# A change to a kernel

A Trainium2 kernel in raw Bass. Each change is traced through the code before it is run; then its result is given, and at the end why.

## The inputs

From the reference program:

~~~python
D_MODEL = 1024
BATCH = 1
SEQ = 256
DEPTH = 2
MEM_LEN = 256
BRANCH_W = D_MODEL
NH_M = 4
DV_M = BRANCH_W // NH_M
DQK_M = DV_M // 2
MLSTM_CHUNK = 64
CONV_K = 4
SGU_GROUPS = 4
SGU_CHUNK = 128
D_SGU = BRANCH_W
NH_X = 4
DH_X = BRANCH_W // NH_X
N_BRANCH = 3
DFF = 256 * ((8 * D_MODEL // 3 + 255) // 256)
N_NORMS = 7
EPS = 1e-6
NEG_INIT = -1e30
W_IN_SIZES = (2 * NH_M * DQK_M, NH_M * DV_M, NH_M * DV_M, NH_M, NH_M, D_SGU, D_SGU, NH_X * DH_X, N_BRANCH * BRANCH_W)
W_IN_COLS = sum(W_IN_SIZES)
GRID_W = 64
CTX_LEN = 256
NORM_EPS = 1e-6
FFN_DIM = 4 * D_MODEL
HEAD_DIM = 64
RWKV_DIM = D_MODEL // 2
RWKV_HEADS = RWKV_DIM // HEAD_DIM
DECAY_LORA = 64
AAA_LORA = 64
GATE_LORA = 128
RWKV_COLS = 3 * RWKV_DIM + DECAY_LORA + AAA_LORA + GATE_LORA
RWKV_GN_EPS = 64e-5
DIFF_V = 2 * HEAD_DIM
DIFF_HEADS = (D_MODEL // 2) // DIFF_V
DIFF_QK = DIFF_HEADS * 2 * HEAD_DIM
DIFF_COLS = 2 * DIFF_QK + DIFF_HEADS * DIFF_V
HYB_IN = RWKV_COLS + DIFF_COLS
Q_BLOCK = 128
def setup_inputs(seed=0):
    out = dict(first_inputs(seed))
    for name, value in second_inputs(seed + 1).items():
        if name != "x":
            out[name + "_2"] = value
    return out
def setup_inputs(seed=0):
    import zlib
    import numpy as np
    out = dict(_drawn_inputs(seed))
    spreads = {}
    factors = {'b_i': 8.0, 'norm_f_g_2': 3.006}
    for name, (base, spread) in spreads.items():
        noise = np.random.default_rng([zlib.crc32(name.encode()), seed]).standard_normal(out[name].shape)
        drawn = base * np.exp(spread * noise) if base else spread * noise
        out[name] = jnp.asarray(drawn.astype(out[name].dtype))
    for name, factor in factors.items():
        out[name] = (out[name] * factor).astype(out[name].dtype)
    return out
~~~

## The kernel

This version passes the check below. Parts that the changes do not touch are left out, as marked.

~~~python
import itertools
import math
from contextlib import ExitStack
import concourse.bass as bass
import numpy as np
from concourse import mybir
F32 = mybir.dt.float32
F32R = mybir.dt.float32r
ALU = mybir.AluOpType
ACT = mybir.ActivationFunctionType
AX = mybir.AxisListType.X
P = 128
# ... lines 13 to 28 left out
        self.block, self.nc = c.block, c.nc
        self.steps_done = c.ctx.enter_context(c.nc.semaphore(name))
# ... lines 31 to 33 left out
class Core:
    def __init__(self, nc, block, ctx):
        self.nc, self.block, self.ctx = nc, block, ctx
        self.steps_done = ctx.enter_context(nc.semaphore("steps_done"))
# ... lines 38 to 64 left out
        self.ps = ctx.enter_context(nc.psum_tensor("banks", [P, 8, BANK], F32))
# ... lines 66 to 128 left out
        at = self.steps
# ... lines 130 to 159 left out
    def split_input(self, x, hi, lo):
        at, made = self.steps, self.inputs_split
        pieces = [slice(k, k + KD // 4) for k in range(0, KD, KD // 4)]
        @self.block.scalar
        def _(s):
            s.wait_ge(self.steps_done, at)
            for piece in pieces:
                s.activation(hi[:, piece, :], x[:, piece, :], ACT.Copy).then_inc(self.input_hi_made, 1)
# ... lines 168 to 194 left out
    def hi_unit(self, s, u, chunk, unit, x=None):
        s.wait_ge(self.raw_arrived[u], chunk * 16 + 16)
        s.wait_ge(self.multiplied, unit + u + 1)
        last = s.activation(self.w_hi[:, u % 2, :], self.raw[:, u, :], ACT.Copy)
        if x is not None:
            last = s.activation(self.stage_hi(u, x), x, ACT.Copy)
# ... lines 201 to 203 left out
        last = v.tensor_tensor(self.w_lo[:, u % 2, :], self.raw[:, u, :], self.w_hi[:, u % 2, :].bitcast(F32),
                               ALU.subtract)
# ... lines 206 to 212 left out
    def split_unit(self, source, shape, x=None):
# ... lines 214 to 220 left out
        def _(s):
# ... lines 222 to 224 left out
            last = s.activation(hi, raw, ACT.Copy)
            if x is not None:
                last = s.activation(self.staged[:, n % RING, 0:1, :], x, ACT.Copy)
# ... lines 228 to 245 left out
    def gemm(self, count, source, shape, product, take_scalar, take_vector, after_scalar=False,
             finish=None, more=False, hold=None, tiles_made=None):
        nc, at, g0 = self.nc, self.steps, self.taken
        ahead, left, h0 = self.units_ahead, self.left_to_empty, self.next_half
        c0, m0 = self.chunks, self.chunks * UNITS
        pairs = (count - 1) // 2 if count >= 5 and not finish else 0
# ... lines 252 to 279 left out
        def _(pe):
# ... lines 281 to 291 left out
            if pairs:
                with pe.Fori(0, pairs) as i:
                    multiply(i * 2 + 1, 1)
                    multiply(i * 2 + 2, 0)
            for chunk in range(1 + 2 * pairs, count):
                multiply(chunk, chunk % 2)
        @self.block.scalar
        def _(s):
# ... lines 300 to 309 left out
            if pairs:
                with s.Fori(0, pairs) as i:
                    split_and_empty(i * 2 + 1, 1)
                    split_and_empty(i * 2 + 2, 0)
            for chunk in range(1 + 2 * pairs, count):
# ... lines 315 to 318 left out
        def _(v):
# ... lines 320 to 331 left out
            if pairs:
                with v.Fori(0, pairs) as i:
                    split_and_empty(i * 2 + 1, 1)
                    split_and_empty(i * 2 + 2, 0)
            for chunk in range(1 + 2 * pairs, count):
# ... lines 337 to 365 left out
    def gemm_token_major(self, tiles, count, source, width, take_scalar, take_vector, after_scalar=False,
                         more=False, hold=None, tiles_made=None):
# ... lines 368 to 392 left out
        nc, at = self.nc, self.steps
# ... lines 394 to 478 left out
    def take_rows(self, out, tiles):
        ps = self.ps
        @self.block.scalar
        def _(s):
            s.wait_ge(self.steps_done, self.steps)
            for t in range(tiles):
                last = s.activation(out[:, t, 0:BANK], ps[:, 2 * t, :], ACT.Copy)
# ... lines 486 to 493 left out
    def transposes(self, quads):
        ident, ps = self.ident, self.ps
        batches = [quads[n:n + 4] for n in range(0, len(quads), 4)]
        def banks_of(n, which):
            for b, (srcs, dst) in enumerate(batches[n]):
                if b % 2 == which:
                    m = srcs[0].shape[-1]
                    yield ps[0:m, n % 2 * 4 + b, 0:len(srcs) * P].rearrange("p (j t) -> p j t", t=P), dst
        for n in range(len(batches) + 1):
# ... lines 503 to 513 left out
            if n:
                @self.block.scalar
                def _(s):
                    s.wait_ge(self.steps_done, at)
                    for src, dst in banks_of(n - 1, 0):
                        last = s.activation(dst, src, ACT.Copy)
# ... lines 520 to 532 left out
    def input_from(self, x, hi, lo, tiles):
        self.split_first_weights()
        at, t0, made, ident = self.steps, self.inputs_transposed, self.inputs_split, self.ident
# ... lines 536 to 548 left out
        def _(s):
            s.wait_ge(self.steps_done, at)
            for n, (t, k) in enumerate(quads):
                s.wait_ge(self.input_transposed, t0 + n + 1)
                s.activation(place(hi, t, k), bank(n), ACT.Copy).then_inc(self.input_hi_made, 1)
# ... lines 554 to 684 left out
    c.after = c.sb("mask_row_after_column", [P, NT, SEQ])
# ... lines 686 to 724 left out
def copy_halves(c, dst):
    def scalar(i, half, s):
        last = None
        for n in dst.scalar:
            last = s.activation(dst.place(i, n), dst.bank(half * 4 + n), ACT.Copy)
        return last
    def vector(i, half, v):
        last = None
# ... lines 733 to 737 left out
    def __init__(self, c, place, banks, width=BANK):
# ... lines 739 to 741 left out
        self.bank = lambda b: c.ps[:, b, 0:width]
def token_copies(c, dst, tiles, width=BANK):
# ... lines 744 to 747 left out
        self.behind, self.parts, self.part = behind, parts, 0
# ... lines 749 to 752 left out
        self.emitted, self.numbers, self.banks = False, {}, None
class Stream:
# ... lines 755 to 813 left out
    def take(self, stretch):
        c, part = self.c, stretch.part
# ... lines 816 to 828 left out
        def _(v):
# ... lines 830 to 832 left out
            which = (part,) if stretch.parts > 1 else ()
            last = stretch.take_vector(v, stretch.banks, *which) if stretch.take_vector else None
# ... lines 835 to 902 left out
        for half in range(2) if u < full else (u % 2,):
# ... lines 904 to 960 left out
    for t, ch in enumerate(c.tile):
# ... lines 962 to 970 left out
    for t, ch in enumerate(c.tile):
# ... lines 972 to 980 left out
    for t, ch in enumerate(c.tile):
# ... lines 982 to 990 left out
    for t, ch in enumerate(c.tile):
        feature_major(c, ch, c.y[:, t, :], x, t, 2 * t)
    stream.split_ahead(3)
def feature_major(c, ch, y, x, t, banks):
# ... lines 995 to 999 left out
    for q in range(2):
# ... lines 1001 to 1010 left out
        def _(s):
            s.wait_ge(ch.turned, ch.turns + q + 1)
            s.activation(place(hi, q), bank(q), ACT.Copy).then_inc(ch.hi_made, 1)
# ... lines 1014 to 1068 left out
    ch = c.side
# ... lines 1070 to 1109 left out
    ch = c.side
# ... lines 1111 to 1133 left out
def mlstm(c, qk_t, v_tok, og, gates, lf, out, temps, stretches):
    heads, dv = 4, 256
    scale = float(P) ** -0.5
    ch, ps, sm = c.side, c.ps, c.small
# ... lines 1138 to 1157 left out
    def bank(first, h, cut=SEQ):
# ... lines 1159 to 1184 left out
    for t in range(NT):
# ... lines 1186 to 1232 left out
        def _(s):
            s.wait_ge(ch.steps_done, ch.steps)
            s.activation(s_t[:, 0:2, 0:n], four(4, n)[:, 0:2, :], ACT.Copy).then_inc(ch.steps_done, 1)
# ... lines 1236 to 1263 left out
        yield from group_norms(ch, [bank(6, h) for h in range(heads)], [y[:, h, :] for h in range(heads)], stats, mv,
                               rs, d2)
# ... lines 1266 to 1321 left out
    ch, ps, sm = c.side, c.ps, c.small
# ... lines 1323 to 1367 left out
def memory_attention(c, q_t, k_t, v_tok, out, p, p_t, stretch):
    heads, dh = 4, 256
    scale = float(dh) ** -0.5
    ch, ps = c.side, c.ps
# ... lines 1372 to 1376 left out
    for t in range(NT):
# ... lines 1378 to 1425 left out
        def _(s):
            s.wait_ge(ch.steps_done, ch.steps)
            s.activation(p_t[:, 0:2, :], four(6)[:, 0:2, :], ACT.Copy).then_inc(ch.steps_done, 1)
# ... lines 1429 to 1460 left out
def first_block(c, a):
# ... lines 1462 to 1505 left out
        ch, m = c.side, c.mod_pieces
        u, area = m % UNITS, m // UNITS - c.mod_groups
        slot = cols(z, c.mods_at[m], 2, BANK)
        bank, columns = 6 + area // 2, slice(area % 2 * SEQ, (area % 2 + 1) * SEQ)
# ... lines 1510 to 1522 left out
    def modulation_sums():
        ch, first, pieces = c.side, c.mod_groups, c.mod_pieces
# ... lines 1525 to 1529 left out
        def _(s):
            s.wait_ge(c.mods_multiplied, pieces)
            s.wait_ge(ch.steps_done, ch.steps)
            for i in range(count):
                last = s.activation(mod_rows[:, i, :], c.ps[:, 6 + i // 2, i % 2 * SEQ:(i % 2 + 1) * SEQ], ACT.Copy)
# ... lines 1535 to 1591 left out
        ch = c.side
# ... lines 1593 to 1613 left out
        ch = c.side
# ... lines 1615 to 1624 left out
    def feed_forward_streams(layer, which):
        w_gu, w_down = a["w_ffn_gu"][layer, which], a["w_ffn_down"][layer, which]
# ... lines 1627 to 1657 left out
        ch = c.side
# ... lines 1659 to 1703 left out
        ch = c.side
# ... lines 1705 to 1781 left out
    def mixing_stretches(layer, st, side):
# ... lines 1783 to 1788 left out
        def features_by(dst):
            def scalar(s, banks):
                return s.activation(dst, bank_features(c, banks), ACT.Copy)
# ... lines 1792 to 1796 left out
        def eight(s, banks):
            return s.activation(if_rows, c.ps[0:8, banks, 0:SEQ], ACT.Copy)
# ... lines 1799 to 1807 left out
        out += [rows_of(D, i, v_tok, ACT.Copy) for i in range(2)]
# ... lines 1809 to 1818 left out
        out += [Stretch(token_units(w_mkv, D + i * BANK), from_memory[1],
                        rows_by(v_mem[:, :, i * BANK:(i + 1) * BANK], ACT.Copy)) for i in range(2)]
        st["kv"] = out[-1]
        def gate(which, i):
            at = (2 * which + i) % 4
            def scalar(s, banks):
                if which == 2:
                    s.wait_ge(c.taken_by_vector, st[f"merge 0 {i}"].taken)
                return s.activation(gates[:, at, :, :], c.ps[:, banks:banks + 2, :], ACT.Sigmoid)
            return Stretch(token_units(w_in, 6 * D + 8 + which * D + i * BANK), token, scalar)
        def merge(which, i):
            gate = gates[:, (2 * which + i) % 4, :, :]
            total = merged[:, :, i * BANK:(i + 1) * BANK]
            def vector(v, banks):
                if which == 0:
# ... lines 1834 to 1838 left out
            def ready():
                name = ("y_m", "y_s", "y_x")[which]
# ... lines 1841 to 1845 left out
            return Stretch(token_units(w_branch[which], i * BANK), tokens_times(c, (more_in, more_in, x_in)[which]),
                           None, vector, ready=ready if i == 0 else None)
        out += [gate(which, i) for which in range(2) for i in range(2)]
        for which in range(3):
            if which == 1:
                out += [gate(2, i) for i in range(2)]
                st["gates"] = out[-1]
            out += [merge(which, i) for i in range(2)]
            for i in range(2):
                st[f"merge {which} {i}"] = out[i - 2]
            st[f"merge {which}"] = out[-1]
# ... lines 1857 to 1923 left out
        last = layer == DEPTH - 1
        columns = itertools.chain(modulation_sums(), modulation_groups(3, 0 if last else MOD_SLOTS + 3))
# ... lines 1926 to 1938 left out
HEADS, HD = 8, 64
# ... lines 1940 to 1962 left out
def shape_constants():
# ... lines 1964 to 1974 left out
    blockwise = np.concatenate([np.stack(merges, 1)[0:P // 2, :, 0:P // 2]] * 2, 0)
    tok = np.arange(SEQ)
    inv = np.float32(10000.0) ** (-np.arange(0, 32, 2, dtype=np.float32) / np.float32(32))
    row = (tok // 64).astype(np.float32)[:, None] * inv
    col = (tok % 64).astype(np.float32)[:, None] * inv
# ... lines 1980 to 1982 left out
    return {
        "pick": ((j % STRIP == t[:, 0:4] % 2) & (j // STRIP % 2 == t[:, 0:4] // 2)).reshape(P, 2, 2).astype(np.float32),
        "shifts": np.stack([shift, from_next, from_before], 1).astype(np.float32),
        "sums": np.stack([sum_forward, sum_backward, strictly_before, halves], 1).astype(np.float32),
        "blockwise": blockwise.astype(np.float32),
# ... lines 1988 to 2011 left out
def modulated_input(c, layer, which, tiles, y, hi, lo, stream=None):
    chains, ps = c.rows_chains[:tiles], c.ps
    ss = cols(c.small, 0, ROWS)
    xs = [(c.h, c.hc)[t // NT][:, t % NT, :] for t in range(tiles)]
    shift, scale = (c.mods[:, layer, (3 * which + n) * KD:(3 * which + n + 1) * KD, :] for n in range(2))
# ... lines 2017 to 2062 left out
    def parts(t, ch):
        tokens = slice(t * P, (t + 1) * P)
        @ch.block.scalar
        def _(s):
            s.wait_ge(ch.steps_done, ch.steps)
            s.activation(hi[:, :, tokens], features(t), ACT.Copy).then_inc(ch.steps_done, 1)
# ... lines 2069 to 2096 left out
class Gate:
# ... lines 2098 to 2108 left out
    def spread(self, banks, free):
# ... lines 2110 to 2122 left out
        def _(s):
            for seq in range(self.seqs):
                s.wait_ge(c.gates_multiplied, multiplied + seq + 1)
                s.activation(two_halves(self.dst[:, seq, :]), c.ps[:, banks + 2 * seq:banks + 2 * seq + 2, :],
                             ACT.Copy).then_inc(c.gates_spread, 1)
# ... lines 2128 to 2134 left out
    for t, ch in enumerate(c.rows_chains[:tiles]):
# ... lines 2136 to 2154 left out
class Mixing:
    def __init__(self, c, a):
# ... lines 2157 to 2162 left out
        self.blockwise = cols(c.arena, CONTEXT, 9, HD)
# ... lines 2164 to 2166 left out
        self.sums = c.future[:, :, :].rearrange("p a (b t) -> p (a b) t", t=P)
# ... lines 2168 to 2181 left out
        c.load(self.blockwise, a["blockwise"])
        c.load(self.sums, a["sums"])
# ... lines 2184 to 2193 left out
def mixed_tokens(c, m, ch, attended):
    ps, rows, quarter = c.ps, m.rows, Q_AT // 4
# ... lines 2196 to 2229 left out
        two = slice(seq * NT, (seq + 1) * NT)
# ... lines 2231 to 2256 left out
        for bank, src in ((0, low), (1, gd)):
# ... lines 2258 to 2268 left out
    def _(s):
        s.wait_ge(ch.steps_done, ch.steps)
        s.activation(m.low_t.rearrange("p a t -> p (a t)"), ps[:, 0, :], ACT.Copy).then_inc(ch.steps_done, 1)
# ... lines 2272 to 2304 left out
    def _(s):
# ... lines 2306 to 2308 left out
        s.activation(gates, ps[:, 0:4, :], ACT.Copy).then_inc(ch.steps_done, 1)
# ... lines 2310 to 2312 left out
def differential_attention(c, m, n, ch, attended):
    scale = HD ** -0.5
    ps, small, x_t = c.ps, c.small, cols_of(c.x_t)
    first_bank = 4 + 2 * n
# ... lines 2317 to 2322 left out
    at = 128 + 8 * n
# ... lines 2324 to 2358 left out
    def turned(srcs, dst):
        @ch.block.tensor
        def _(pe):
            pe.wait_ge(ch.steps_done, ch.steps)
            for t, src in enumerate(srcs):
                for i in range(4):
                    last = pe.transpose(ps[:, first_bank + t, i * P:(i + 1) * P], src[:, i * P:(i + 1) * P],
# ... lines 2366 to 2370 left out
        def _(s):
            s.wait_ge(ch.steps_done, ch.steps)
            s.activation(dst[:, :, 0:P], ps[:, first_bank, :].rearrange("p (i t) -> p i t", t=P),
                         ACT.Copy).then_inc(ch.steps_done, 1)
        @ch.block.vector
        def _(v):
            v.wait_ge(ch.steps_done, ch.steps)
            v.tensor_copy(dst[:, :, P:2 * P],
                          ps[:, first_bank + 1, :].rearrange("p (i t) -> p i t", t=P)).then_inc(ch.steps_done, 1)
# ... lines 2380 to 2383 left out
    for t in range(NT):
# ... lines 2385 to 2388 left out
        def _(s):
            s.wait_ge(ch.steps_done, ch.steps)
            s.activation(sw[:, :, 0, :], x[:, :, 1, :], ACT.Copy)
            s.activation(sw[:, :, 1, :], x[:, :, 0, :], ACT.Copy).then_inc(ch.steps_done, 1)
# ... lines 2393 to 2419 left out
    for tile in range(ROWS):
        for h in (2 * n, 2 * n + 1):
# ... lines 2422 to 2425 left out
            banks = ps[:, first_bank:first_bank + 2, 0:width]
            out = q[:, tile, h * P:(h + 1) * P]
            @ch.block.tensor
            def _(pe):
                pe.wait_ge(ch.steps_done, ch.steps)
                for i, (left, right) in enumerate(((qr_t, kr_t), (qp_t, kc_t)) if main else ((qc_t, kc_t),)):
                    for b in range(2):
                        half = slice(b * HD, (b + 1) * HD)
                        last = pe.matmul(ps[:, first_bank + b, i * SEQ:(i + 1) * SEQ], left[half, h, tokens],
# ... lines 2435 to 2480 left out
            def _(pe):
                pe.wait_ge(ch.steps_done, ch.steps)
                for j in range(keys):
                    last = pe.transpose(ps[:, first_bank, j * P:(j + 1) * P], p_all[:, 0, j * P:(j + 1) * P],
# ... lines 2485 to 2489 left out
            def _(s):
                s.wait_ge(ch.steps_done, ch.steps)
                s.activation(p_t[:, 0:keys, :], ps[:, first_bank, 0:width].rearrange("p (j t) -> p j t", t=P),
                             ACT.Copy).then_inc(ch.steps_done, 1)
# ... lines 2494 to 2496 left out
            def _(pe):
                pe.wait_ge(ch.steps_done, ch.steps)
                for j in range(keys):
                    last = pe.matmul(ps[:, first_bank + 1, 0:P], p_t[:, j, :],
# ... lines 2501 to 2505 left out
            def _(v):
                v.wait_ge(ch.steps_done, ch.steps)
                v.tensor_scalar(out, ps[:, first_bank + 1, 0:P], ratio[:, 0:1], None,
# ... lines 2509 to 2571 left out
def delta_rule_output(c, m, tile, ch, bonus, gain, shift, params, ready):
# ... lines 2573 to 2575 left out
    mine = bonus[:, 0, tile, :]
# ... lines 2577 to 2580 left out
    def _(v):
# ... lines 2582 to 2586 left out
        v.tensor_tensor(mine, mine, bonus[:, 1, tile, :], ALU.add).then_inc(ch.steps_done, 1)
# ... lines 2588 to 2590 left out
    def _(v):
        v.wait_ge(ch.steps_done, ch.steps)
        v.tensor_scalar(mean, mean, 1.0 / HD, None, ALU.mult)
        v.tensor_scalar(mine, mine, 0.5, None, ALU.mult).then_inc(ch.steps_done, 1)
# ... lines 2595 to 2621 left out
    def _(s):
        s.wait_ge(ch.steps_done, ch.steps)
        s.activation(ss, ss, ACT.Sqrt).then_inc(ch.steps_done, 1)
    @ch.block.vector
    def _(v):
        v.wait_ge(ch.steps_done, ch.steps)
        v.tensor_tensor(heads_of(square), heads_of(v_tok), over_width(mine), ALU.mult).then_inc(ch.steps_done, 1)
    ch.steps += 2
    yield
    @ch.block.vector
    def _(v):
        v.wait_ge(ch.steps_done, ch.steps)
        v.reciprocal(ss, ss)
        v.tensor_tensor(square, square, shift, ALU.add).then_inc(ch.steps_done, 1)
    ch.steps += 1
    yield
    @ch.block.vector
    def _(v):
        v.wait_ge(ch.steps_done, ch.steps)
        v.tensor_tensor(y_h, y_h, over_width(ss), ALU.mult).then_inc(ch.steps_done, 1)
    ch.steps += 1
    yield
    @ch.block.vector
    def _(v):
        v.wait_ge(ch.steps_done, ch.steps)
        v.tensor_tensor(y, y, gain, ALU.mult).then_inc(ch.steps_done, 1)
    ch.steps += 1
    yield
    @ch.block.vector
    def _(v):
        v.wait_ge(ch.steps_done, ch.steps)
        v.tensor_tensor(y, y, square, ALU.add).then_inc(ch.steps_done, 1)
    ch.steps += 1
    yield
    @ch.block.vector
    def _(v):
        v.wait_ge(ch.steps_done, ch.steps)
        v.tensor_tensor(y, y, g, ALU.mult).then_inc(ch.steps_done, 1)
    ch.steps += 1
    yield
def hybrid_mixer(c, a, out):
    m = Mixing(c, a)
    rows, ps, small, w = m.rows, c.ps, c.small, c.work
    c.gemm_token_major(range(ROWS), 6, column_chunks(a["hy_w_in_2"][0], 0), BANK,
                       *token_copies(c, rows, range(ROWS)), more=True, tiles_made=c.tiles_made)
    n = HYB - 6 * BANK
    c.gemm_token_major(range(ROWS), 1, column_chunks(a["hy_w_in_2"][0], 6 * BANK, n), n,
                       *token_copies(c, rows[:, :, 6 * BANK:], range(ROWS), n))
    c.loaded()
    kk, y_all, low_t, up, state, blockwise, sums = m.kk, m.y_all, m.low_t, m.up, m.state, m.blockwise, m.sums
    w0, a0, k_a, r_k = m.w0, m.a0, m.k_a, m.r_k
    r, k, v_tok = (rows[:, :, n * RW:(n + 1) * RW] for n in range(3))
    half_heads = HEADS // 2
    pairs = half_heads // 2
    half_width = half_heads * HD
    rate = math.exp(-0.5)
    bonus = cols(small, 32, 2, ROWS, HEADS)
    x_t = cols_of(c.x_t)
    pieces = [cols(w, 7168 + 512 * n, 512) for n in range(9)] + [m.k_k]
    pieces += [c.spare_lo[:, n * 512:(n + 1) * 512] for n in range(4)]
    pieces += [cols(x_t, 512 * n, 512) for n in range(8)]
    pieces += [c.raw[:, n // 2, n % 2 * 512:n % 2 * 512 + 512] for n in range(8)]
    gain, shift = pieces[28:30]
    def by_heads(x):
        return x.rearrange("p (h t) -> p h t", t=P)
    def by_bank(x):
        return x.rearrange("p (b i t) -> p b i t", b=2, i=pairs)
    def over_heads(mask):
        return mask.unsqueeze(1).unsqueeze(1).broadcast_to([P, 2, pairs, HD])
    def block(x, b, h):
        return x[b * HD:(b + 1) * HD, h % 2, h // 2, :]
    blocks = [(b ^ turn, 2 * i + b) for i in range(pairs) for turn in range(2) for b in range(2)]
    class Group:
        def __init__(self, d, q):
            self.d, self.q, n = d, q, 2 * d + q
            self.chain, self.pooled, self.pools = c.scans[n], c.pooled[n], 0
            self.columns = slice(half_width * q, half_width * (q + 1))
            self.first_bank = 2 * n
            mine = pieces[7 * n:7 * n + 7]
            self.alpha, self.rho = mine[0][:, 0:256], mine[0][:, 256:512]
            self.beta, self.kappa = mine[1][:, 0:256], mine[1][:, 256:512]
            self.turned_ar, self.turned_bk = mine[2], mine[3]
            self.level, self.half = (by_bank(mine[0][:, 256 * m:256 * m + 256]) for m in range(2))
            self.both_inverses = mine[4].rearrange("p (b m) -> p b m", b=2)
            self.inv, self.inv_t = (self.both_inverses[:, :, P * m:P * m + P].rearrange("p b (i t) -> p b i t", i=pairs)
                                    for m in range(2))
            self.whole_inv_t = by_heads(mine[5])
            self.lower, self.corner = (by_bank(mine[6][:, 256 * m:256 * m + 256]) for m in range(2))
            at = 1792 * n
            self.sig_w, self.sig_a, self.kks, self.kmod, self.e_in, self.e_out, self.part = (
                cols(w, at + 256 * m, 256) for m in range(7))
            self.sigs = cols(w, at, 512)
            self.g1_t, self.g2_t, self.g3_t = (cols(w, at + 512 * m, half_heads, P) for m in range(3))
            self.r, self.u = self.part, mine[3][:, 0:256]
            self.ends = cols(small, 96 + 4 * n, pairs, 2)
            self.state = state[:, d, pairs * q:pairs * (q + 1), :]
        def bank(self, n, first=0, width=BANK, parts=P):
            return ps[0:parts, self.first_bank + n, first:first + width]
        def both(self, first, width):
            return ps[:, self.first_bank:self.first_bank + 2, first:first + pairs * width].rearrange(
                "p b (i t) -> p i b t", t=width)
        def by_banks(self, first):
            return ps[:, self.first_bank:self.first_bank + 2, first:first + pairs * HD].rearrange(
                "p b (i t) -> p b i t", t=HD)
        def of_block(self, b, h, first):
            at = first + h // 2 * HD
            return ps[b * HD:(b + 1) * HD, self.first_bank + h % 2, at:at + HD]
        def row(self, turned, which, h):
            b = h % 2 * HD
            return turned[b:b + HD, which * 256 + h // 2 * P:which * 256 + (h // 2 + 1) * P]
        def before(self, h):
            b = h % 2 * HD
            return self.state[b:b + HD, h // 2, :]
    def head(x, h):
        return x[:, h * HD:(h + 1) * HD]
    def in_pairs(x):
        return x.rearrange("p (i b) t -> p i b t", b=2)
    groups = [Group(d, q) for d in range(2) for q in range(2)]
    y_written, y_ends = {}, [[] for _ in range(ROWS)]
    def chunk(g, tile, first_of_scan):
        d, ch = g.d, g.chain
        strict, strict_t, incl_t = ((blockwise[:, 6, :], sums[:, 2, :], c.upto[:, :]) if d == 0 else
                                    (blockwise[:, 7, :], c.after[:, 0, 0:P], c.onward[:, :]))
        late, early = (1, 0) if d == 0 else (0, 1)
        late_rows, early_rows = (slice(b * HD, (b + 1) * HD) for b in (late, early))
        kk_g, r_g, k_g, v_g = (x[:, tile, g.columns] for x in (kk, r, k, v_tok))
        def pooled(engine):
            engine.wait_ge(g.pooled, g.pools)
        @ch.block.tensor
        def _(pe):
            pe.wait_ge(ch.steps_done, ch.steps)
            pe.matmul(g.bank(0, 0, 256), low_t[0:HD, tile, :], up[d][0:HD, g.columns], start=True, stop=True)
            pe.matmul(g.bank(1, 0, 256), low_t[HD:P, tile, :], up[d][HD:P, g.columns], start=True,
                      stop=True).then_inc(ch.steps_done, 1)
        ch.steps += 1
        yield
        @ch.block.vector
        def _(v):
            v.wait_ge(ch.steps_done, ch.steps)
            v.tensor_tensor(g.sig_w, g.bank(0, 0, 256), w0[d][:, g.columns], ALU.add)
            v.tensor_tensor(g.sig_a, g.bank(1, 0, 256), a0[d][:, g.columns], ALU.add).then_inc(ch.steps_done, 1)
        ch.steps += 1
        yield
        @ch.block.scalar
        def _(s):
            s.wait_ge(ch.steps_done, ch.steps)
            s.activation(g.sigs, g.sigs, ACT.Sigmoid).then_inc(ch.steps_done, 1)
        ch.steps += 1
        yield
        @ch.block.tensor
        def _(pe):
            pe.wait_ge(ch.steps_done, ch.steps)
            pe.matmul(g.bank(0, 0, 256), sums[:, d, :], g.sig_w, start=True, stop=True)
            for i in range(pairs):
                last = pe.matmul(g.bank(1, 2 * i, 2), g.sig_w[:, i * P:(i + 1) * P], sums[:, 3, 0:2], start=True,
                                 stop=True)
            last.then_inc(ch.steps_done, 1)
        @ch.block.vector
        def _(v):
            v.wait_ge(ch.steps_done, ch.steps)
            v.tensor_tensor(g.beta, kk_g, g.sig_a, ALU.mult)
            v.scalar_tensor_tensor(g.part, g.sig_a, -1.0, k_a[:, g.columns], ALU.add,
                                   ALU.mult).then_inc(ch.steps_done, 1)
        @ch.block.scalar
        def _(s):
            s.wait_ge(ch.steps_done, ch.steps)
            s.activation(g.kks, g.sig_w, ACT.Exp, scale=rate).then_inc(ch.steps_done, 1)
        ch.steps += 3
        yield
        @ch.block.scalar
        def _(s):
            s.wait_ge(ch.steps_done, ch.steps)
            s.activation(g.e_in, g.bank(0, 0, 256), ACT.Exp, scale=-rate)
            s.activation(g.e_out, g.bank(0, 0, 256), ACT.Exp, scale=rate)
            s.activation(g.ends, g.bank(1, 0, 4).rearrange("p (i e) -> p i e", e=2), ACT.Exp,
                         scale=-rate).then_inc(ch.steps_done, 1)
        @ch.block.vector
        def _(v):
            v.wait_ge(ch.steps_done, ch.steps)
            v.scalar_tensor_tensor(g.kmod, g.part, 1.0, k_g, ALU.add, ALU.mult).then_inc(ch.steps_done, 1)
        @ch.block.gpsimd
        def _(p):
            p.wait_ge(ch.steps_done, ch.steps)
            p.tensor_tensor(g.kks, g.kks, kk_g, ALU.mult).then_inc(g.pooled, 1)
        ch.steps += 2
        g.pools += 1
        yield
        @ch.block.gpsimd
        def _(p):
            p.wait_ge(ch.steps_done, ch.steps)
# ... lines 2812 to 2832 left out
        def _(pe):
            pe.wait_ge(ch.steps_done, ch.steps)
            for n, src in enumerate((g.alpha, g.rho, g.beta, g.kappa)):
                for i in range(pairs):
                    last = pe.transpose(g.bank(n // 2, n % 2 * 256 + i * P, P), src[:, i * P:(i + 1) * P],
                                        c.ident[:, :])
            last.then_inc(ch.steps_done, 1)
        ch.steps += 1
        yield
        @ch.block.scalar
        def _(s):
            s.wait_ge(ch.steps_done, ch.steps)
            s.activation(g.turned_ar, g.bank(0), ACT.Copy).then_inc(ch.steps_done, 1)
        @ch.block.vector
        def _(v):
            v.wait_ge(ch.steps_done, ch.steps)
            v.tensor_copy(g.turned_bk, g.bank(1)).then_inc(ch.steps_done, 1)
        ch.steps += 2
        yield
        def grams(pe, first, lhs, rhs):
            for h in range(half_heads):
                last = pe.matmul(g.bank(h % 2, first + h // 2 * P, P), lhs(h), rhs(h), start=True, stop=True)
            return last
        @ch.block.tensor
        def _(pe):
            pe.wait_ge(ch.steps_done, ch.steps)
            for i in range(pairs):
                for rows_of, columns_of, first in ((0, 0, 0), (1, 1, 0), (late, early, P)):
                    for h in (2 * i, 2 * i + 1):
                        pe.matmul(g.of_block(rows_of, h, first),
                                  g.row(g.turned_ar, 0, h)[:, rows_of * HD:(rows_of + 1) * HD],
                                  g.row(g.turned_bk, 0, h)[:, columns_of * HD:(columns_of + 1) * HD],
                                  start=True, stop=True)
            grams(pe, 256, lambda h: g.row(g.turned_bk, 1, h),
                  lambda h: g.row(g.turned_ar, 0, h)).then_inc(ch.steps_done, 1)
        @ch.block.vector
        def _(v):
            v.wait_ge(ch.steps_done, ch.steps)
            v.wait_ge(g.pooled, bonus_made)
            v.reduce_sum(bonus[:, d, tile, half_heads * g.q:half_heads * (g.q + 1)], heads_of(g.part, half_heads),
                         AX).then_inc(ch.steps_done, 1)
        ch.steps += 2
        yield
        def over_pairs(mask):
            return mask.unsqueeze(1).unsqueeze(1).broadcast_to([P, pairs, 2, P])
        @ch.block.vector
        def _(v):
            v.wait_ge(ch.steps_done, ch.steps)
            v.tensor_tensor(g.lower, g.by_banks(0), over_heads(strict), ALU.mult)
            v.tensor_copy(g.corner[late_rows], g.by_banks(P)[late_rows])
            v.tensor_tensor(in_pairs(g.g1_t), g.both(256, P), over_pairs(strict_t),
                            ALU.mult).then_inc(ch.steps_done, 1)
        ch.steps += 1
        def masked(n):
            @ch.block.gpsimd
            def _(p):
                p.wait_ge(ch.steps_done, ch.steps)
                p.tensor_tensor(g.level, g.lower, over_heads(blockwise[:, n, :]), ALU.mult).then_inc(g.pooled, 1)
            g.pools += 1
        masked(0)
        yield
        @ch.block.tensor
        def _(pe):
            pe.wait_ge(ch.steps_done, ch.steps)
            grams(pe, 0, lambda h: g.row(g.turned_bk, 0, h), lambda h: g.row(g.turned_ar, 1, h))
            grams(pe, 256, lambda h: g.row(g.turned_bk, 1, h),
                  lambda h: g.row(g.turned_ar, 1, h)).then_inc(ch.steps_done, 1)
        ch.steps += 1
        yield
        @ch.block.vector
        def _(v):
            v.wait_ge(ch.steps_done, ch.steps)
            v.tensor_tensor(in_pairs(g.g2_t), g.both(0, P), over_pairs(incl_t), ALU.mult)
            v.tensor_tensor(in_pairs(g.g3_t), g.both(256, P), over_pairs(incl_t), ALU.mult)
            pooled(v)
            v.tensor_tensor(g.inv, over_heads(blockwise[:, 8, :]), g.level, ALU.subtract).then_inc(ch.steps_done, 1)
        ch.steps += 1
        masked(1)
        yield
        @ch.block.tensor
# ... lines 2913 to 2927 stand in the diff
            @ch.block.tensor
            def _(pe):
# ... lines 2930 to 2937 stand in the diff
                masked(n + 1)
            yield
            @ch.block.scalar
            def _(s):
                s.wait_ge(ch.steps_done, ch.steps)
                s.mul(g.half, g.by_banks(256), -1.0).then_inc(ch.steps_done, 1)
            ch.steps += 1
            yield
            @ch.block.tensor
# ... lines 2947 to 2956 stand in the diff
            @ch.block.vector
            def _(v):
                v.wait_ge(ch.steps_done, ch.steps)
                if n < LEVELS - 2:
                    last = v.tensor_tensor(g.both_inverses, g.both_inverses,
                                           ps[:, g.first_bank:g.first_bank + 2, 0:256], ALU.add)
                else:
                    for b in range(2):
                        part = slice(b * HD, (b + 1) * HD)
                        v.tensor_tensor(in_pairs(g.whole_inv_t)[part].rearrange("p i b t -> p b i t")[:, :, :, part],
                                        g.inv_t[part], g.by_banks(P)[part], ALU.add)
                    last = v.tensor_tensor(g.inv, g.inv, g.by_banks(0), ALU.add)
                last.then_inc(ch.steps_done, 1)
            ch.steps += 1
            yield
        @ch.block.tensor
# ... lines 2973 to 2979 stand in the diff
        yield
# ... lines 2981 to 2994 stand in the diff
        ending = g.ends[:, :, 1 - d:2 - d].broadcast_to([P, pairs, HD])
        if not first_of_scan:
            @ch.block.vector
            def _(v):
                v.wait_ge(ch.steps_done, ch.steps)
                v.tensor_tensor(g.state, g.state, starts, ALU.mult).then_inc(ch.steps_done, 1)
        ch.steps += 1 if first_of_scan else 2
        yield
        @ch.block.scalar
        def _(s):
            s.wait_ge(ch.steps_done, ch.steps)
            s.activation(in_pairs(g.whole_inv_t)[early_rows].rearrange("p i b t -> p b i t")[:, :, :, late_rows],
                         g.by_banks(P)[early_rows], ACT.Copy).then_inc(ch.steps_done, 1)
        ch.steps += 1
        yield
        @ch.block.tensor
        def _(pe):
            pe.wait_ge(ch.steps_done, ch.steps)
            for h in range(half_heads):
                last = pe.matmul(g.bank(h % 2, h // 2 * HD, HD), g.g1_t[:, h, :], head(v_g, h), start=h < 2,
                                 stop=first_of_scan, skip_group_check=True)
            for h in range(0 if first_of_scan else half_heads):
                last = pe.matmul(g.bank(h % 2, h // 2 * HD, HD), g.row(g.turned_ar, 0, h), g.before(h), start=False,
                                 stop=True, skip_group_check=True)
            last.then_inc(ch.steps_done, 1)
        ch.steps += 1
        yield
        @ch.block.scalar
        def _(s):
            s.wait_ge(ch.steps_done, ch.steps)
            s.mul(g.r.rearrange("p (i b t) -> p i b t", i=pairs, b=2), g.both(0, HD), -1.0).then_inc(ch.steps_done, 1)
        ch.steps += 1
        yield
        @ch.block.tensor
        def _(pe):
            pe.wait_ge(ch.steps_done, ch.steps)
            for h in range(half_heads):
                last = pe.matmul(g.bank(0, 256 + h * HD, HD), g.whole_inv_t[:, h, :], head(g.r, h), start=True, stop=True)
            last.then_inc(ch.steps_done, 1)
        ch.steps += 1
        yield
        @ch.block.scalar
        def _(s):
            s.wait_ge(ch.steps_done, ch.steps)
            s.activation(g.u, g.bank(0, 256, 256), ACT.Copy).then_inc(ch.steps_done, 1)
        ch.steps += 1
        yield
        @ch.block.tensor
        def _(pe):
            pe.wait_ge(ch.steps_done, ch.steps)
            if not last_of_scan(g, tile):
                for i in range(pairs):
                    for left, right in ((g.beta, g.u), (g.kappa, v_g)):
                        for h in (2 * i, 2 * i + 1):
                            out = ps[h % 2 * HD:(h % 2 + 1) * HD, g.first_bank, 128 + i * HD:128 + (i + 1) * HD]
                            pe.matmul(out, head(left, h), head(right, h), start=left is g.beta, stop=left is g.kappa)
            for h in range(0 if first_of_scan else half_heads):
                pe.matmul(g.bank(h % 2, h // 2 * HD, HD), g.row(g.turned_ar, 1, h), g.before(h), start=h < 2,
                          stop=False, skip_group_check=True)
            for h in range(half_heads):
                out = g.bank(h % 2, h // 2 * HD, HD)
                pe.matmul(out, g.g2_t[:, h, :], head(g.u, h), start=first_of_scan and h < 2, stop=False,
                          skip_group_check=True)
                last = pe.matmul(out, g.g3_t[:, h, :], head(v_g, h), start=False, stop=True, skip_group_check=True)
            last.then_inc(ch.steps_done, 1)
        ch.steps += 1
        yield
        y_g = y_all[:, tile, g.columns].rearrange("p (i b t) -> p i b t", i=pairs, b=2)
        gained = g.bank(0, 128, 128).rearrange("p (i t) -> p i t", t=HD)
        other = y_written.get((tile, g.q))
        @ch.block.vector
        def _(v):
            v.wait_ge(ch.steps_done, ch.steps)
            if other is None:
                last = v.tensor_copy(y_g, g.both(0, HD))
            else:
                v.wait_ge(*other)
                last = v.tensor_tensor(y_g, y_g, g.both(0, HD), ALU.add)
            if last_of_scan(g, tile):
                pass
# ... lines 3075 to 3090 left out
    orders = (2, 3, 0, 1), (3, 2, 1, 0)
# ... lines 3092 to 3094 left out
        after, ahead = (slice(HD, P), slice(0, HD)) if g.d == 0 else (slice(0, HD), slice(HD, P))
# ... lines 3096 to 3108 left out
    attend, tiles = c.attend, c.rows_chains
# ... lines 3110 to 3128 left out
    after, ticks, late = None, 0, False
    while running:
        for s in list(running):
            if s in running and next(s, True):
# ... lines 3133 to 3136 left out
                if s in attention and not any(x in running for x in attention):
                    running.append(outputs())
                    late = True
        ticks += 1
        if late and after is not None and ticks >= after + STAGGER:
            running += [scan(g, chain_ends([mixing] + attend)) for g in groups[2:4]]
            late = False
# ... lines 3144 to 3184 left out
        columns = bass.ds(i * BANK, BANK)
# ... lines 3186 to 3227 left out
class StateSpaceInput:
    def __init__(self, c, a, parts, x):
# ... lines 3230 to 3240 left out
        at = {"xs": 0, "b": D_IN // P, "c": D_IN // P + SSD_G}
        self.sizes_turned = None
        whole, main = x, tuple(part[:, :, 0:SEQ] for part in x)
        def step_sizes(s, banks):
            return s.activation(self.dt_t, c.ps[0:SSD_HEADS, banks, :], ACT.Copy)
# ... lines 3246 to 3273 left out
    def taps_of(self, first, dst, bank, blocks, seqs):
        c, taps, conv_b = self.c, self.parts.taps, self.parts.conv_b
        def scalar(s, banks):
            for n in range(blocks):
# ... lines 3278 to 3280 left out
        def vector(v, banks, part=None):
# ... lines 3282 to 3299 left out
        c, ch = self.c, self.c.side
# ... lines 3301 to 3308 left out
    def rows(self):
        c, ch = self.c, self.c.side
        pairs = [(stretch, self.xs_t[:, 2 * i:2 * i + 2], self.xs[:, :, i * SEQ:(i + 1) * SEQ])
                 for i, stretch in enumerate(self.inputs)]
        pairs += [(stretch, self.b_t[:, 2 * i:2 * i + 2], self.b_tok[:, :, i * SEQ:(i + 1) * SEQ])
# ... lines 3314 to 3327 left out
        def _(s):
            s.wait_ge(ch.steps_done, ch.steps)
            s.activation(self.dt_raw.rearrange("p t h -> p (t h)"), c.ps[:, 7, 0:ROWS * SSD_HEADS],
                         ACT.Copy).then_inc(ch.steps_done, 1)
        ch.steps += 1
        self.sizes_turned = (ch.steps_done, ch.steps)
        for i, (stretch, src, dst) in enumerate(pairs):
# ... lines 3335 to 3352 left out
            def _(s):
                s.wait_ge(ch.steps_done, ch.steps)
                s.activation(dst[:, 0:NT], c.ps[:, banks, :].rearrange("p (t n) -> p t n", t=NT),
                             ACT.Copy).then_inc(ch.steps_done, 1)
# ... lines 3357 to 3369 left out
        c, ch = self.c, self.c.side
# ... lines 3371 to 3379 left out
        c, ch, raw, (t1, t2, t3) = self.c, self.c.steps_of_size, self.raw, self.temps
# ... lines 3381 to 3443 left out
        skip, last = 1, c.taken
# ... lines 3445 to 3450 left out
def ssd_mixer(c, a, out, parts, inputs):
    ps, small, w = c.ps, c.small, c.work
# ... lines 3453 to 3456 left out
    before = cols_of(c.future)[:, 2 * P:3 * P]
# ... lines 3458 to 3462 left out
    class Scan:
        def __init__(self, d, q):
            n = 2 * d + q
            self.chain, self.pooled, self.pools = c.scans[n], c.decays_spread[n], 0
            self.first_bank, self.q, self.other, self.first_rows = 2 * n, q, None, None
# ... lines 3468 to 3479 left out
        def bank(self, n):
            return ps[:, self.first_bank + n, :]
        def two_banks(self, width):
            return ps[:, self.first_bank:self.first_bank + 2, :].rearrange("p b (h d) -> p (b h) d", d=width)
    def chunk(g, tile, first, last_chunk):
        ch, main = g.chain, tile < NT
        tokens = slice(tile % NT * P, (tile % NT + 1) * P)
        start = ch.steps
        sums = range(0, 1) if first else range(1, 2) if last_chunk else range(0, 3)
        exs = slice(sums[0], sums[-1] + 1)
# ... lines 3490 to 3510 left out
        def _(pe):
            pe.wait_ge(ch.steps_done, start)
            for n in sums:
# ... lines 3514 to 3656 left out
    def in_turn(running, late, ticks):
        at = 0
        while running or late:
            if late and at == ticks:
                running, late = running + late, []
# ... lines 3662 to 3687 left out
    for t, ch in enumerate(c.tile):
# ... lines 3689 to 3703 left out
    for t, ch in enumerate(c.tile):
# ... lines 3705 to 3725 left out
        def _(s):
            s.wait_ge(ch.steps_done, ch.steps)
            for k in range(SSD_G):
                last = s.activation(y_t[:, k, t * P:(t + 1) * P], turned(k), ACT.Copy, scale=parts.gain[:, k:k + 1])
# ... lines 3730 to 3780 left out
        tiles = NT if last_layer else ROWS
# ... lines 3782 to 3794 left out
        banks = 4 * tokens // BANK
# ... lines 3796 to 3816 left out
        block = ctx.enter_context(nc.Block())
# ... lines 3818 to 3850 left out
        last = c.steps
# ... lines 3852 to 3876 left out
~~~

## The check

Each version is built for the chip and then run in the instruction-level simulator with its race detector on. The run must end, and the outputs must be finite and agree with the reference within bounds. A version can fail by a data race, a semaphore race, a deadlock, NaN or inf, wrong values, a read of memory that it has not written, or a refusal by the build. The simulator fills memory that was never written with NaN and refuses most reads of bytes that still belong to an earlier tile.

## Change 1, to the kernel above

~~~diff
--- before.py
+++ after.py
@@ -2913,15 +2913,17 @@
         def _(pe):
             pe.wait_ge(ch.steps_done, ch.steps)
             for b, h in blocks:
-                last = pe.matmul(g.of_block(b, h, P), block(g.inv, b, h), blockwise[b * HD:(b + 1) * HD, 8, :],
-                                 start=True, stop=True)
+                one = blockwise[b * HD:(b + 1) * HD, 8, :]
+                pe.matmul(g.of_block(b, h, P), block(g.inv, b, h), one, start=True, stop=True)
+                last = pe.matmul(g.of_block(1 - b, h, 0), one, block(g.inv, b, h), start=True, stop=True)
             last.then_inc(ch.steps_done, 1)
         ch.steps += 1
         yield
         @ch.block.scalar
         def _(s):
             s.wait_ge(ch.steps_done, ch.steps)
-            s.activation(g.inv_t, g.by_banks(P), ACT.Copy).then_inc(ch.steps_done, 1)
+            s.activation(g.both_inverses, ps[:, g.first_bank:g.first_bank + 2, 0:256],
+                         ACT.Copy).then_inc(ch.steps_done, 1)
         ch.steps += 1
         yield
         for n in range(1, LEVELS - 1):
@@ -2930,8 +2932,8 @@
                 pooled(pe)
                 pe.wait_ge(ch.steps_done, ch.steps)
                 for b, h in blocks:
-                    last = pe.matmul(g.of_block(b, h, 256), block(g.level, b, h), block(g.inv_t, b, h), start=True,
-                                     stop=True)
+                    last = pe.matmul(g.of_block(1 - b, h, 256), block(g.level, b, h), block(g.inv_t, b, h),
+                                     start=True, stop=True)
                 last.then_inc(ch.steps_done, 1)
             ch.steps += 1
             if n + 1 < LEVELS - 1:
@@ -2947,10 +2949,9 @@
             def _(pe):
                 pe.wait_ge(ch.steps_done, ch.steps)
                 for b, h in blocks:
-                    pe.matmul(g.of_block(b, h, P), block(g.inv, b, h), block(g.half, b, h), start=True, stop=True)
-                for b, h in blocks:
-                    last = pe.matmul(g.of_block(b, h, 0), block(g.half, b, h), block(g.inv, b, h), start=True,
-                                     stop=True)
+                    inv, half = block(g.inv, 1 - b, h), block(g.half, 1 - b, h)
+                    pe.matmul(g.of_block(b, h, P), inv, half, start=True, stop=True)
+                    last = pe.matmul(g.of_block(1 - b, h, 0), half, inv, start=True, stop=True)
                 last.then_inc(ch.steps_done, 1)
             ch.steps += 1
             yield
@@ -2973,7 +2974,7 @@
         def _(pe):
             pe.wait_ge(ch.steps_done, ch.steps)
             for h in range(half_heads):
-                last = pe.matmul(g.of_block(early, h, 0), block(g.corner, late, h),
+                last = pe.matmul(g.of_block(late, h, 0), block(g.corner, late, h),
                                  g.whole_inv_t[late_rows, h, late_rows], start=True, stop=True)
             last.then_inc(ch.steps_done, 1)
         ch.steps += 1
@@ -2981,14 +2982,14 @@
         @ch.block.scalar
         def _(s):
             s.wait_ge(ch.steps_done, ch.steps)
-            s.mul(g.half[early_rows], g.by_banks(0)[early_rows], -1.0).then_inc(ch.steps_done, 1)
+            s.mul(g.half[late_rows], g.by_banks(0)[late_rows], -1.0).then_inc(ch.steps_done, 1)
         ch.steps += 1
         yield
         @ch.block.tensor
         def _(pe):
             pe.wait_ge(ch.steps_done, ch.steps)
             for h in range(half_heads):
-                last = pe.matmul(g.of_block(early, h, P), block(g.inv, early, h), block(g.half, early, h), start=True,
+                last = pe.matmul(g.of_block(early, h, P), block(g.inv, late, h), block(g.half, late, h), start=True,
                                  stop=True)
             last.then_inc(ch.steps_done, 1)
         starts = g.ends[:, :, d:d + 1].broadcast_to([P, pairs, HD])
~~~

### Trace

1. The hunks in order.
- H1 (PE): adds a second matmul per block, `one.T @ inv`, into `of_block(1 - b, h, 0)`; the transpose into `of_block(b, h, P)` stays.
- H2 (ACT): the copy widens from `g.inv_t` to `g.both_inverses`, reading columns 0:256 of both banks.
- H3 (PE, level loop): the `level × inv_t` output moves to partition half `1 - b`.
- H4 (PE, level loop): two loops merge into one; operands come from half `1 - b`; outputs go to `(b, h, P)` and `(1 - b, h, 0)`.
- H5 (PE): the corner product moves from `early` to `late` partitions.
- H6 (ACT): `g.half` is written on `late_rows` from `late_rows`.
- H7 (PE): the operands come from `late`; the output stays `early`.
- No semaphore, `ch.steps` count or allocation changes.

2. Geometry. HD = 64, half_heads = 4, pairs = 2. `of_block(b, h, first)` is partitions 64b:64b+64, bank `first_bank + h % 2`, columns `first + h // 2 * 64`. `blocks` = (0,0), (1,1), (1,0), (0,1), (0,2), (1,3), (1,2), (0,3). The operands' start partition sets the row tile and the output's start partition sets the column tile. `both_inverses` is [P, 2, 256], with `inv` in columns 0:128 and `inv_t` in 128:256 of each bank index, matching the PSUM columns.

3. H1 values. Does the swap land where later reads expect it? `block(g.inv, b, h)` and `one` both sit on half b. The old line used `blockwise[.., 8, :]` as identity, and it is built as two stacked copies. The first matmul gives inv_bᵀ on half b, columns 128+. The second gives inv_b on half 1-b, columns 0+. Over the eight blocks each (half, bank, pair) at columns 0:128 is written exactly once, and likewise at 128:256. All are `start=True, stop=True`, so clearing the bits loses nothing.

4. H2. The read covers 128 partitions × 2 banks × 256 columns, all written in step 3. The out shape [P, 2, 256] equals the in shape, the same pattern as the vector add `ps[:, g.first_bank:g.first_bank + 2, 0:256]`. ACT now overwrites `g.inv`; its readers are H1's matmuls, and `s.wait_ge(ch.steps_done, ch.steps)` follows the increment on the last of them. The gpsimd `masked(1)` touches `level`, `lower` and its `blockwise` mask only. After H2, `inv` on half p holds block 1-p, and `inv_t` on half p holds block p transposed.

5. H3 values. The operands are on half b: level_bᵀ @ inv_bᵀ, written to half 1-b at columns 256+. `s.mul(g.half, g.by_banks(256), -1.0)` then puts half_b on partitions 1-b, the same side as inv_b. The layouts agree.

6. H4 values. For (b, h), `inv` and `half` from partitions 1-b are inv_b and half_b. invᵀ @ half goes to `(b, h, P)` and is added to `inv_t` half b. halfᵀ @ inv goes to `(1 - b, h, 0)` and is added to `inv` half 1-b. At the last level `whole_inv_t` takes `g.inv_t[part] + by_banks(P)[part]`, unswapped as before. The first, middle and last levels have the same layout. `LEVELS` is defined in lines left out and does not alter this.

7. H5 to H7 values, d = 0 (late = 1, early = 0). H5 writes cornerᵀ @ whole_inv_t[late, late] to partitions 64:128, columns 0:128. H6 reads those partitions and writes `half[late_rows]`. H7 reads `block(g.inv, late, h)`, which holds inv_early by step 4, and `half` late, so both operands start at partition 64. The product equals the old inv_earlyᵀ @ half, on `early` at columns 128+, where the ACT copy reads `g.by_banks(P)[early_rows]`. For d = 1 the halves mirror. The values are preserved throughout.

8. PE bank conflicts. The Trainium skill, "PSUM — Partial Sum Buffer", states that different row tiles may not access one bank at the same time, while column tiles may. The measured collision is for different row tiles writing one bank × quadrant. The skill's "TensorE: Matmul & The Clock Gate" page says matmuls start and end in program order, and that matmuls on different row groups run concurrently. The question is which pairs (row r, bank k, output half c) the new order brings close together.

9. The old order as a reference. Every old matmul in these loops has c = r. The sequence of (r, k) is (0,0), (1,1), (1,0), (0,1), (0,0), ... Different rows therefore share a bank at distance 2, as with (0,0) and (1,0), but never share a quadrant within one step.

10. H1 sequence as (r, k, c), first trips:
- m1 (0,0,0), m2 (0,0,1)
- m3 (1,1,1), m4 (1,1,0)
- m5 (1,0,1), m6 (1,0,0)
- m7 (0,1,0), m8 (0,1,1)
- m9 (0,0,0)

The adjacent pairs across a row change are m2/m3 (banks 0 and 1) and m6/m7 (banks 0 and 1), which differ in bank. However, m2 (row 0) and m5 (row 1) both write bank 0, partitions 64:128, at columns 0:64 and 128:192, with no semaphore between them. That pairing is new. The same holds for m4/m7 in bank 1 and m6/m9 in bank 0.

11. Does anything separate m2 from m5? Between them stand m3 and m4 on row tile 1, and m5 uses the same row tile as m4 and m3. It needs its own weights in those rows, and the LDWEIGHTS overlap is stated for a differing row group or the background buffer. m5 streams through row tile 1 behind m3 and m4, and m3 starts no earlier than m2. m2 has the same 64 columns as each of them, so two full matmul lengths pass before m5 begins. The Trainium skill does not say how a detector treats this distance.

12. Evidence from printed unchanged code. In the gram step, per i, the outputs are `of_block(rows_of, h, first)` with operand rows `h % 2` and bank `h % 2`, so each bank sees one row tile and offers no comparison. The final state step does: `g.g2_t[:, h, :]` (128 rows) alternates with `g.row(g.turned_ar, 1, h)` (64 rows) and the `head(left, h)` products in bank `first_bank`, on overlapping partitions without semaphores. There, h = 3 on row 1 writes bank 1, and the full-row matmul for h = 1 writes bank 1 two matmuls later. Those share rows, which is the same separation argued in step 11.

13. H4 sequence has row 1-b: (1,0,0), (1,0,1), (0,1,1), (0,1,0), (0,0,1), (0,0,0), (1,1,0), (1,1,1). The structure matches H1. Each row change also changes bank, and a return to a bank from the other row comes behind two matmuls. H3 has c = 1-r throughout: (0,0,1), (1,1,0), (1,0,0), (0,1,1), so different rows never share a quadrant. H5 and H7 use the single row tile `late` throughout.

14. Waits and legality. The step counts are unchanged, and each `then_inc` stays on the last matmul, which completes last in program order. Merging H4's loops removes no wait. Outputs start at partition 0 or 64, and the operand pairs share a start partition, so an off-diagonal tile such as (0, 64) is a legal position. ACT in H6 reads and writes the same partitions.

15. Weighing. The values trace as equal, every new read has a writer under a semaphore, and the waits are intact. The riskiest new access is m2 against m5 (and the H4 analogue): different row tiles in one bank and quadrant at distance three. The ordering `blocks = [(b ^ turn, 2 * i + b) ...]` closes it by changing bank at every row change and placing two same-row matmuls in between. A conflict report there remains possible. The forecast is a pass.

Verdict before the run: it passes the check (chance of passing: 66 in 100).

### Result

The version failed with a data race.

~~~text
PsumBankConflict: PSUM bank conflict (core 0): PE WRITE(banks) and the earlier PE WRITE(banks) both use PSUM bank 0, partitions 64-95, and nothing orders them: the earlier instruction is PE instruction #10708 and engine PE is only synchronized with PE instructions through #10698. PSUM collision: two Tensor Engine matmuls from different row tiles (stationary operands at SBUF partitions 0 and 64, tiling mode 64x64) write the same PSUM bank quadrant (partitions 64-127 and 64-127) without ordering. The PE array runs different row tiles of one tiling mode concurrently; on trn2 this is NRT error 1004 (PSUM_COLLISION) at 4 or more fp32 columns per matmul and silently wrong sums at 1-2 columns.
Prior Instruction I-26801 :  PE Matmult out=[dt.float32@banks_set+262144:[[4096, 64], [1, 64]]] in=[dt.float32@arena_set+38016:[[40576, 64], [1, 64]], dt.float32@arena_set+19072:[[40576, 64], [1, 64]]] start_tensor_calc=True stop_tensor_calc=True tile_size=(64, 64) tile_position=(0, 64) 
Current Instruction I-26804 :  PE Matmult out=[dt.float32@banks_set+262272:[[4096, 64], [1, 64]]] in=[dt.float32@arena_set+2615936:[[40576, 64], [1, 64]], dt.float32@arena_set+2634880:[[40576, 64], [1, 64]]] start_tensor_calc=True stop_tensor_calc=True tile_size=(64, 64) tile_position=(64, 64) 
~~~

## Trying a fix

Step 10 found it: I-26801, tile_position (0, 64), is m2 and I-26804, (64, 64), is m5; banks_set+262144 and +262272 are bank 0, partition 64, columns 0 and 128. Step 13's H4 repeats it. With no wait or explicit drain added inside H1 and H4, each bank quadrant needs one row tile there; splitting the inverses by bank keeps the pairing.

~~~diff
--- before.py
+++ after.py
@@ -2704,5 +2704,5 @@
             self.level, self.half = (by_bank(mine[0][:, 256 * m:256 * m + 256]) for m in range(2))
             self.both_inverses = mine[4].rearrange("p (b m) -> p b m", b=2)
-            self.inv, self.inv_t = (self.both_inverses[:, :, P * m:P * m + P].rearrange("p b (i t) -> p b i t", i=pairs)
+            self.inv, self.inv_t = (by_bank(mine[4][:, 256 * m:256 * m + 256])
                                     for m in range(2))
             self.whole_inv_t = by_heads(mine[5])
@@ -2727,4 +2727,7 @@
             at = first + h // 2 * HD
             return ps[b * HD:(b + 1) * HD, self.first_bank + h % 2, at:at + HD]
+        def of_inverse(self, m, b, h):
+            at = h % 2 * P + h // 2 * HD
+            return ps[b * HD:(b + 1) * HD, self.first_bank + m, at:at + HD]
         def row(self, turned, which, h):
             b = h % 2 * HD
@@ -2915,6 +2918,6 @@
             for b, h in blocks:
                 one = blockwise[b * HD:(b + 1) * HD, 8, :]
-                pe.matmul(g.of_block(b, h, P), block(g.inv, b, h), one, start=True, stop=True)
-                last = pe.matmul(g.of_block(1 - b, h, 0), one, block(g.inv, b, h), start=True, stop=True)
+                pe.matmul(g.of_inverse(1, b, h), block(g.inv, b, h), one, start=True, stop=True)
+                last = pe.matmul(g.of_inverse(0, 1 - b, h), one, block(g.inv, b, h), start=True, stop=True)
             last.then_inc(ch.steps_done, 1)
         ch.steps += 1
@@ -2951,6 +2954,6 @@
                 for b, h in blocks:
                     inv, half = block(g.inv, 1 - b, h), block(g.half, 1 - b, h)
-                    pe.matmul(g.of_block(b, h, P), inv, half, start=True, stop=True)
-                    last = pe.matmul(g.of_block(1 - b, h, 0), half, inv, start=True, stop=True)
+                    pe.matmul(g.of_inverse(1, b, h), inv, half, start=True, stop=True)
+                    last = pe.matmul(g.of_inverse(0, 1 - b, h), half, inv, start=True, stop=True)
                 last.then_inc(ch.steps_done, 1)
             ch.steps += 1
@@ -2966,6 +2969,6 @@
                         part = slice(b * HD, (b + 1) * HD)
                         v.tensor_tensor(in_pairs(g.whole_inv_t)[part].rearrange("p i b t -> p b i t")[:, :, :, part],
-                                        g.inv_t[part], g.by_banks(P)[part], ALU.add)
-                    last = v.tensor_tensor(g.inv, g.inv, g.by_banks(0), ALU.add)
+                                        g.inv_t[part], by_bank(g.bank(1, 0, 256))[part], ALU.add)
+                    last = v.tensor_tensor(g.inv, g.inv, by_bank(g.bank(0, 0, 256)), ALU.add)
                 last.then_inc(ch.steps_done, 1)
             ch.steps += 1
~~~

Bank 0 takes only `inv` and bank 1 only `inv_t`. In H1 and H4 each bank half is then written from one row tile. `both_inverses` still matches columns 0:256 of both banks, and no count or allocation changes. The new risk is the layout: every reader of `inv` and `inv_t` must follow it, and a use in a left-out line would give wrong values. All the printed readers do follow it, so a pass is likely. Chance of passing: 88 in 100.

The patched version passed the check.

The run confirms that the patched version passes; on a chip it was not run. It cures the fault: in H1 and H4 each bank half has one row tile per step. No wait is added and the pairing stays. "Bank 0 takes only `inv` and bank 1 only `inv_t`" is too wide: `g.of_block(1 - b, h, 256)` writes both banks, in a separate step. The H4 hunk was not tested alone.

## Why change 1 failed

The message and the Trainium skill, "PSUM — Partial Sum Buffer", give the rule: two row tiles of one tiling mode must not write one bank quadrant unsynchronised. Before the change, output half `b` in H1 and H4 was written only by row tile `b`. That page measured error 1004 for such writes, so a chip is exposed; whether m2 and m5 overlap in this kernel was not run on one.

The trace in hindsight. Step 11 dismissed step 10's pair with "two full matmul lengths pass before m5 begins". It assumed that m3 and m4 run one after the other and that distance orders the writes. By step 10's own triples, m1 to m4 occupy four different tiles, (0,0), (0,64), (64,64) and (64,0), and matmuls on different tiles, row or column, can run at the same time, so m4 need not wait for m3. The PSUM page cited in step 8 leaves synchronisation between row tiles to software, and H1 has only the `pe.wait_ge(ch.steps_done, ch.steps)` ahead of its loop.

Step 12's comparison set 128-row matmuls against 64-row ones, whereas the rule concerns row tiles of one tiling mode. The two kinds do not alternate either: the loop over `g.row(g.turned_ar, 1, h)` ends before the loop over `g.g2_t` begins. It also miscounted: the first full-row matmul for h = 1 comes three matmuls after the 64-row one for h = 3, not two. Step 13 excused the merged loop on the same ground as step 11. Step 15 was false in saying that `blocks` closes the risk: its order changes banks but adds no wait. The patched version needs no wait because it changes which bank each product enters.

To carry over. When a change moves the operands or the output of a matmul that uses only part of the array's rows to other partitions or another bank, list (row tile, bank, quadrant) for every matmul between two PE waits that each show the earlier matmuls complete. Two row tiles of one tiling mode writing one bank quadrant conflict unless PE waits for the earlier write to complete before the later one, and a few matmuls in between do not order them.
